# A change to a kernel

A Trainium2 kernel in raw Bass. Each change is traced through the code before it is run; then its result is given, and at the end why.

## The inputs

From the reference program:

~~~python
D_MODEL = 1024
BATCH = 1
SEQ = 512
DEPTH = 1
RWKV_HEADS = 8
RWKV_HEAD = 64
RWKV_W = RWKV_HEADS * RWKV_HEAD
DIFF_HEADS = 4
DIFF_QK = 64
DIFF_V = 2 * DIFF_QK
DIFF_W = DIFF_HEADS * DIFF_V
MIX_W = RWKV_W + DIFF_W
DECAY_LORA = 64
ICLR_LORA = 64
GATE_LORA = 160
RWKV_COLS = [RWKV_W, RWKV_W, RWKV_W, DECAY_LORA, ICLR_LORA, GATE_LORA]
SHIFT_COLS = sum(RWKV_COLS)
DIFF_COLS = [DIFF_HEADS * 2 * DIFF_QK, DIFF_HEADS * 2 * DIFF_QK, DIFF_W]
PROJ_W = SHIFT_COLS + sum(DIFF_COLS)
D_FF = 2816
FFN_RES = 0.5
Q_BLOCK = 128
NORM_EPS = 1e-6
GN_EPS = 64e-5
SUBLN_EPS = 1e-5
_first_inputs = first_inputs
_narrow_inputs = first_inputs
GRID_W = 64
CTX_LEN = 256
D_CONV = 1024
CONV_WIDTH = 31
N_HEADS = 8
QK_NOPE = 128
QK_ROPE = 64
V_DIM = 128
Q_LORA = 384
KV_LORA = 256
ROPE_THETA = 10000.0
ATTN_SCALE = (QK_NOPE + QK_ROPE) ** -0.5
D_FF_2 = ((8 * D_MODEL // 3 + 255) // 256) * 256
EPS = 1e-6
_OFF_Q = 2 * D_CONV
_OFF_KV = _OFF_Q + Q_LORA
_OFF_KR = _OFF_KV + KV_LORA
def setup_inputs(seed=0):
    out = dict(first_inputs(seed))
    for name, value in second_inputs(seed + 1).items():
        if name != "x":
            out[name + "_2"] = value
    for name, value in third_inputs(seed + 2).items():
        if name != "x":
            out[name + "_3"] = value
    return out
def setup_inputs(seed=0):
    import zlib
    import numpy as np
    out = dict(_drawn_inputs(seed))
    spreads = {}
    factors = {'g_q_2': 3.362,
     'g_kv_2': 3.874,
     'ln1_g_3': 2.697,
     'p_3': 5.81,
     'ln1_b_3': 6.504,
     'ple_gate_w_3': 8.0,
     'ple_proj_w_3': 5.798}
    for name, (base, spread) in spreads.items():
        noise = np.random.default_rng([zlib.crc32(name.encode()), seed]).standard_normal(out[name].shape)
        drawn = base * np.exp(spread * noise) if base else spread * noise
        out[name] = __import__('jax').numpy.asarray(drawn.astype(out[name].dtype))
    for name, factor in factors.items():
        out[name] = (out[name] * factor).astype(out[name].dtype)
    return out
~~~

## The kernel

This version passes the check below. Parts that the changes do not touch are left out, as marked.

~~~python
import itertools
from contextlib import ExitStack, contextmanager
import concourse.bass as bass
from concourse import mybir
F32 = mybir.dt.float32
F32R = mybir.dt.float32r
ALU = mybir.AluOpType
ACT = mybir.ActivationFunctionType
AX = mybir.AxisListType
P = 128
SEQ = 512
TT = SEQ // P
CTX = 256
KEYS = CTX + SEQ
D = 1024
DT = D // P
RAW = 3
SPLIT = 3
# ... lines 19 to 30 left out
POOLS = (2, 4, 8, 16)
# ... lines 32 to 40 left out
]
VEC = {}
NVEC = 0
for _name, _n in VEC_COLS:
# ... lines 45 to 51 stand in the diff
STACK = 16512
PERSISTENT = (STACK + 4 * (3 * RAW * CHUNK + NVEC + len(MATS) * P + 4 + 2 * DT + 48 + 16 + DT * SEQ) + 95) // 32 * 32
SEM_SETS = (200, 224)
MACRO_SETS = (104, 152)
# ... lines 56 to 58 left out
def stage(nc, *names):
    first = SEM_SETS[_uses[0] % 2]
    _uses[0] += 1
    with ExitStack() as ctx:
        sems = [ctx.enter_context(nc.semaphore(n, first + i)) for i, n in enumerate(names)]
        with nc.Block() as block:
            yield (block, *sems)
        nc.gpsimd.sem_clear(range(first, first + len(names)))
class Macro:
# ... lines 68 to 94 left out
def bcast_mid(ap, n):
    return ap.rearrange("p (a m) -> p a m", a=1).broadcast_to([ap.shape[0], n, ap.shape[1]])
# ... lines 97 to 120 left out
def linear(k, n, unroll, entries, evac_act, evac_dve, banks=4, sems=(), pool=None, credits=()):
    g0 = k.chunk
    k.chunk += n
    with stage(k.nc, "acc_free", *sems) as (block, acc_free, *more):
        S = Kit()
        S.acc_free = acc_free
        S.more = more
        @block.sync
        def _(sp):
            for c in range(g0, g0 + n):
                next_load(k, sp, c)
        @block.scalar
        def _(act):
            for i in range(n):
                next_hi(k, act, g0 + i)
                evac_act(act, i // unroll, i % unroll, S)
        @block.vector
        def _(dve):
            dve.sem_inc(acc_free, banks)
            for name, first in credits:
                dve.sem_inc(more[sems.index(name)], first)
            for i in range(n):
                next_lo(k, dve, g0 + i)
                evac_dve(dve, i // unroll, i % unroll, S)
        if pool is not None:
            @block.gpsimd
            def _(gp):
                pool(gp, S)
# ... lines 149 to 169 left out
def dense(k, n_out, kt, h, evac_act, evac_dve, sems=(), banks=4, pool=None, credits=()):
# ... lines 171 to 180 left out
        def at(eng, j, b, S):
            if b % per == per - 1:
                fl = b // per
                evac(eng, j * tiles + fl, j * (tiles // 2) + fl // 2, fl % banks, S)
        return at
    linear(k, n_out * per, unroll, entries, wrap(evac_act), wrap(evac_dve), banks, sems, pool,
# ... lines 187 to 189 left out
class Background:
    def __init__(self, k, ctx, n, h, banks, evac_act, evac_dve, first=104):
        self.k, self.n, self.h, self.banks = k, n, h, banks
        self.evac_act, self.evac_dve = evac_act, evac_dve
        self.g0, self.at = k.chunk, 0
        k.chunk += n
        self.left, self.passed = (ctx.enter_context(k.nc.semaphore(name, first + i))
                                  for i, name in enumerate(("background_left", "background_passed")))
    def gaps(self, *counts):
        out = []
        for c in counts:
            end = min(8 * self.n, self.at + c)
            out.append(range(self.at, end))
            self.at = end
        return out
# ... lines 205 to 208 left out
    def sp(self, sp, gaps):
        for gap in gaps:
            for i in self.ended(gap):
                next_load(self.k, sp, self.g0 + i)
    def pe(self, pe, gap):
        for s in gap:
            i, t = s // 8, s % 8
            if t == 0:
                pe.wait_ge(self.k.split_ready, self.g0 + i + 1)
                if i >= len(self.banks):
                    pe.wait_ge(self.left, i - len(self.banks) + 1)
# ... lines 220 to 223 left out
    def act(self, act, gap):
        for i in self.ended(gap):
            next_hi(self.k, act, self.g0 + i)
            self.evac_act(act, i, self)
    def dve(self, dve, gap):
        for i in self.ended(gap):
            next_lo(self.k, dve, self.g0 + i)
            self.evac_dve(dve, i, self)
class Idle:
    def gaps(self, *counts):
        return [range(0)] * len(counts)
    def sp(self, sp, gaps):
        pass
    def pe(self, pe, gap):
        pass
    def act(self, act, gap):
        pass
    def dve(self, dve, gap):
        pass
# ... lines 243 to 246 left out
def norm(k, src, nt, n, width, eps, gain, dst, shift=None, center=False, scale_x=None):
    split = isinstance(dst, tuple)
    names = ("sq_ready", "sq_used", "sum_ready", "log_ready", "rstd_ready", "mean_ready", "centred",
             "scaled", "shifted", "hi_ready", "lo_ready")
    with ExitStack() as ctx:
        sq = ctx.enter_context(k.nc.sbuf_tensor(k.name("sq"), [P, 2, n], F32))
        val = ctx.enter_context(k.nc.sbuf_tensor(k.name("val"), [P, 2, n], F32))
# ... lines 254 to 317 left out
def swiglu(k, h, mid):
    with ExitStack() as ctx:
        sg = ctx.enter_context(k.nc.sbuf_tensor(k.name("sg"), [P, 2, SEQ], F32))
# ... lines 321 to 342 left out
        def _(dve):
            dve.scalar_tensor_tensor(dst[:, :, :], y[:, :, :], half, dst[:, :, :],
                                     ALU.mult, ALU.add).then_inc(added, 1)
# ... lines 346 to 348 left out
        def _(act):
            for t in range(nt):
                act.activation(dst[0][:, t0 + t, :], src[:, t, :], ACT.Copy).then_inc(hi_ready, 1)
        @block.vector
        def _(dve):
            for t in range(nt):
                dve.wait_ge(hi_ready, t + 1)
                dve.tensor_tensor(dst[1][:, t0 + t, :], src[:, t, :], dst[0][:, t0 + t, :].bitcast(F32),
                                  ALU.subtract).then_inc(lo_ready, 1)
# ... lines 358 to 368 left out
class Feed:
    def __init__(self, k, m, x, gain, h, sq, tmp, rs, bank):
        self.k, self.x, self.gain, self.h, self.sq, self.tmp, self.rs = k, x, gain, h, sq, tmp, rs
        self.bank = bank
        self.hi, self.lo, self.sq_ready = m.sem("feed_hi"), m.sem("feed_lo"), m.sem("feed_sq_ready")
        self.sq_used, self.logged, self.rs_ready = m.sem("feed_sq_used"), m.sem("feed_log"), m.sem("feed_rs")
# ... lines 375 to 384 left out
        act.activation(self.rs, self.tmp, ACT.Exp, scale=-0.5).then_inc(self.rs_ready, 1)
# ... lines 386 to 406 left out
class Factor:
    def __init__(self, k, m, x, sq, tmp, rs, bank, eps=1e-6):
        self.k, self.x, self.sq, self.tmp, self.rs, self.bank, self.eps = k, x, sq, tmp, rs, bank, eps
        self.sq_ready, self.sq_used = m.sem("factor_sq_ready"), m.sem("factor_sq_used")
        self.logged, self.rs_ready = m.sem("factor_log"), m.sem("factor_rs")
# ... lines 412 to 420 left out
        act.activation(self.rs, self.tmp, ACT.Exp, scale=-0.5).then_inc(self.rs_ready, 1)
    pe_square = Feed.pe_square
class Copies:
    def __init__(self, k, m, tiles, h):
        self.k, self.tiles, self.h = k, tiles, h
        self.hi, self.lo = m.sem("copy_hi"), m.sem("copy_lo")
# ... lines 427 to 443 left out
    def __init__(self, k, m, feed, mid, sg, up):
        self.k, self.feed, self.mid, self.sg, self.up = k, feed, mid, sg, up
        self.g0 = k.chunk
        k.chunk += 2 * FFT
        self.gated, self.silu, self.upped = m.sem("gated"), m.sem("silu_ready"), m.sem("upped")
        self.prod, self.mid_hi, self.mid_lo = m.sem("prod_ready"), m.sem("mid_hi"), m.sem("mid_lo")
    def sp(self, sp):
        for i in range(2 * FFT):
            next_load(self.k, sp, self.g0 + i)
# ... lines 453 to 496 left out
    def __init__(self, k, m, tiles, rows, ring, free):
        self.k, self.tiles, self.rows, self.ring, self.free = k, tiles, rows, ring, free
        self.c_landed, self.c_ready, self.used = m.sem("c_landed"), m.sem("c_ready"), m.sem("mod_used")
        self.landed = [m.sem("mod_landed0"), m.sem("mod_landed1")]
# ... lines 501 to 507 left out
    def sp(self, sp, i):
        if i == 0:
            sp.wait_ge(self.k.chunk_done, self.free)
            sp.dma_start(self.rows, self.k.c_rows).then_inc(self.c_landed, 16)
            self.load(sp, 0)
            self.load(sp, 1)
        elif i >= 3:
            self.load(sp, i - 1)
    def act(self, act):
        act.wait_ge(self.c_landed, 16)
        act.activation(self.rows, self.rows, ACT.Silu).then_inc(self.c_ready, 1)
# ... lines 519 to 536 left out
    def __init__(self, k, m, kt, src, gain, x, y, sq, acc, tmp, a, bank, lead=None, src_ready=None,
                 free=(), mod=None):
        self.k, self.kt, self.src, self.gain, self.x, self.y = k, kt, src, gain, x, y
        self.sq, self.acc, self.tmp, self.a, self.bank = sq, acc, tmp, a, bank
# ... lines 541 to 547 left out
    def sp(self, sp):
        for i in range(DT * self.per):
            next_load(self.k, sp, self.g0 + i)
            if self.mod:
                self.mod.sp(sp, i)
# ... lines 553 to 581 left out
        last = DT * self.per - 1
# ... lines 583 to 604 left out
        act.activation(self.a, self.tmp, ACT.Exp, scale=-0.5).then_inc(self.a_ready, 1)
# ... lines 606 to 614 left out
    def dve(self, dve):
        for i in range(DT * self.per):
            next_lo(self.k, dve, self.g0 + i)
            if self.mod:
                self.mod.dve(dve, i)
            if i % self.per == 0 and i:
                self.dve_sum(dve, i // self.per - 1)
# ... lines 622 to 636 left out
    def __init__(self, k, m, feed, rw, pj, late, rest):
        self.k, self.feed, self.rw, self.pj, self.late, self.rest = k, feed, rw, pj, late, rest
        self.g0 = k.chunk
        k.chunk += SHIFTED
        self.left, self.late_ready, self.mixed = m.sem("left_bank"), m.sem("late_ready"), m.sem("mixed")
    def sp(self, sp):
        for i in range(SHIFTED):
            next_load(self.k, sp, self.g0 + i)
# ... lines 645 to 679 left out
def fold(k, l):
    return k.mats[:, MAT["fold0"] + l // 2, 64 * (l % 2):64 * (l % 2) + 64]
def invert(k, at, xt, tmp, bg=Idle(), slices=(0, 0), pairs=4):
    nc = k.nc
    with ExitStack() as ctx:
        block, m0_ready, masked, t_done, t_copied, x_done, x_added, xt_added, xt_begun = ctx.enter_context(stage(
            nc, "m0_ready", "masked", "t_done", "t_copied", "x_done", "x_added", "xt_added", "xt_begun"))
        width = 64 * pairs
        split = lambda ap: ap.rearrange("p (a n) -> p a n", a=pairs)
        x, t, m = ([tmp[:, 2 * i + g, 0:width] for g in range(2)] for i in range(3))
        eye = k.mats[:, MAT["eye"], 0:64]
        tx, out = [k.ps[:, g, 0:width] for g in range(2)], [k.ps[:, 2 + g, 0:width] for g in range(2)]
        blocks = [(slice(64 * b, 64 * b + 64), slice(64 * p, 64 * p + 64)) for p in range(pairs) for b in range(2)]
        levels = 6
        gaps = bg.gaps(*slices * (levels - 1))
        @block.sync
        def _(sp):
            bg.sp(sp, gaps)
# ... lines 698 to 766 left out
def transpose_tiles(k, pairs):
    with stage(k.nc, "turned", "copied") as (block, turned, copied):
        jobs = [(src, dst, T) for src, dst in pairs for T in range(TT)]
# ... lines 770 to 779 left out
        def _(act):
            for n, (src, dst, T) in enumerate(jobs):
                act.wait_ge(turned, n + 1)
                act.activation(dst[:, T, :], k.ps[:, n % 4, :], ACT.Copy).then_inc(copied, 1)
# ... lines 784 to 797 left out
        def _(pe):
            pe.wait_ge(prod, 2)
            pe.matmul(k.ps[:, 4, 0:2], mat(k, "ones"), lam[:, 0:2], start=True, stop=True).then_inc(summed, 1)
            for T in range(TT):
                for c in range(4):
                    mm = pe.transpose(k.ps[:, T, c * P:(c + 1) * P], v[:, c, T * P:(T + 1) * P], mat(k, "ident"))
                mm.then_inc(turned, 1)
        @block.scalar
        def _(act):
            act.wait_ge(summed, 1)
            act.activation(lam[:, 2:4], k.ps[:, 4, 0:2], ACT.Exp).then_inc(exped, 1)
            for T in range(TT):
                act.wait_ge(turned, T + 1)
                act.activation(vt[:, T, :], k.ps[:, T, :], ACT.Copy).then_inc(copied, 1)
class DiffAttention:
    JOBS = [(h, i) for h in range(4) for i in range(TT)]
    STEPS = 2 * len(JOBS) + 2
    def __init__(self, k, ctx, q, kk, vt, yd, s, pt, st, neg_lam):
        self.k, self.q, self.kk, self.vt, self.yd = k, q, kk, vt, yd
        self.s, self.pt, self.st, self.neg_lam = s, pt, st, neg_lam
        self.at = 0
# ... lines 819 to 823 left out
    def gaps(self, *counts):
        out = []
        for c in counts:
            end = min(self.STEPS, self.at + c)
            out.append(range(self.at, end))
            self.at = end
        return out
    def sp(self, sp, gaps):
        pass
    def pe(self, pe, gap):
        k, jobs = self.k, self.JOBS
        for step in gap:
            n = step // 2
            if step % 2 == 0:
# ... lines 838 to 846 left out
                if n < len(jobs):
                    h, i = jobs[n]
                    w = (i + 1) * P
                    if n:
                        pe.wait_ge(self.masked, 2 * n)
# ... lines 852 to 865 left out
    def dve(self, dve, gap):
        k, s, st = self.k, self.s, self.st
        for step in gap:
# ... lines 869 to 872 left out
            if step % 2 == 0:
# ... lines 874 to 876 left out
                for c in range(2):
# ... lines 878 to 880 left out
                    dve.tensor_tensor(s[:, e, w - P:w], k.ps[:, 4 + c, w - P:w], mat(k, "after"),
                                      ALU.add).then_inc(self.masked, 1)
                for c in range(2):
                    e = 2 * (n % 2) + c
                    dve.wait_ge(self.masked, 2 * n + c + 1)
# ... lines 886 to 905 left out
    def act(self, act, gap):
        k, jobs, s, st = self.k, self.JOBS, self.s, self.st
        for step in gap:
# ... lines 909 to 929 left out
def rwkv_prepare(k, rw, v_tok, sig, iclr, kk, sq, th, lora, pc, w65, i65, p65, q65, one65, lora_d, bg):
    wa, r, key, v = rw[:, 0, :], rw[:, 3:7, :], rw[:, 7:11, :], rw[:, 11:15, :]
    ch = lambda ap: ap.rearrange("p (a n) -> p a n", n=64)
    flat = lambda t: t[:, :, :].rearrange("p a n -> p (a n)")
    gaps = bg.gaps(12, 24, 24, 9, 9, 9, 9)
    names = ("loaded", "turned", "v_kept", "tanh_ready", "up_done", "sig_ready", "kk_ready", "sq_ready", "sum_ready",
             "clamped", "log_ready", "inv_ready", "kk_done", "init")
    more = ("w_ready", "iw_ready", "p_ready", "ip_ready", "t1", "key_ready", "rk_ready", "bonus", "b1", "done")
    with ExitStack() as ctx:
# ... lines 939 to 944 left out
        def _(sp):
            sp.dma_start(lora[:, :], lora_d).then_inc(loaded, 16)
            bg.sp(sp, gaps)
        @block.tensor
        def _(pe):
# ... lines 950 to 956 left out
            pe.wait_ge(v_kept, TT)
# ... lines 958 to 978 left out
        def _(act):
            act.activation(th[:, :], wa[0:64, :], ACT.Tanh).then_inc(tanh_ready, 1)
            for T in range(TT):
                act.wait_ge(turned, T + 1)
                act.activation(v_tok[:, T, :], k.ps[:, T, :], ACT.Copy).then_inc(v_kept, 1)
# ... lines 984 to 1009 left out
        def _(dve):
            for c in range(4):
                dve.tensor_scalar(kk[:, c, :], key[:, c, :], col(k, "k_k", c), None, ALU.mult).then_inc(kk_ready, 1)
# ... lines 1013 to 1028 left out
            for c in range(4):
# ... lines 1030 to 1033 left out
                dve.scalar_tensor_tensor(key[:, c, :], sq[:, c, :], 1.0, key[:, c, :], ALU.add,
# ... lines 1035 to 1037 left out
                dve.scalar_tensor_tensor(sq[:, c, :], r[:, c, :], col(k, "r_k", c), key[:, c, :],
# ... lines 1039 to 1052 left out
                dve.tensor_tensor(ch(r[:, c, :]), ch(r[:, c, :]), p65[:, :, 1:65], ALU.mult).then_inc(done, 1)
                dve.tensor_copy(pc[:, c, :], p65[:, :, 64:65].rearrange("p a n -> p (a n)")).then_inc(done, 1)
                dve.wait_ge(ip_ready, c + 1)
                dve.tensor_tensor(ch(iclr[:, c, :]), ch(iclr[:, c, :]), q65[:, :, 1:65], ALU.mult).then_inc(done, 1)
                dve.tensor_tensor(ch(key[:, c, :]), ch(key[:, c, :]), q65[:, :, 1:65], ALU.mult).then_inc(done, 1)
# ... lines 1058 to 1123 stand in the diff
    r, gate, bonus, out = rw[:, 3:7, :], rw[:, 7:11, :], rw[:, 11:15, :], rw[:, 3:7, :]
    with macro(nc, first=104, counted=False) as m:
        (zeroed, as_ready, r0_ready, u_done, u_ready, s_done, sum_ready, s_ready, y_done, y_half, y_ready,
         loaded, sig_ready, squared, bank_full, bank_left, diff_log, diff_rs, biased,
# ... lines 1128 to 1132 left out
        block = m.block
        AS, U = (0, 5), (1, 6)
        def rows(j):
            return slice(64 * (j % 2), 64 * (j % 2) + 64)
        def cols(f):
            return slice(256 * f, 256 * f + 256)
        def head(h):
            return h // 2, slice(64 * (h % 2), 64 * (h % 2) + 64), slice(h * 64, h * 64 + 64)
        def beside(pe, j):
# ... lines 1142 to 1155 left out
        def _(sp):
            sp.dma_start(g_up[:, :, :], g_up_d.rearrange("p (a n) -> p a n", a=2)).then_inc(loaded, 16)
            sp.wait_ge(loaded, 16)
        @block.gpsimd
        def _(gp):
            for c in range(4):
                gp.tensor_tensor(sq_d[:, c, :], yd[:, c, :], yd[:, c, :], ALU.mult).then_inc(squared, 1)
        @block.tensor
        def _(pe):
            for j in range(8):
                tp, T, tk = rows(j), j // 2, slice(64 * j, 64 * j + 64)
                S = s2[:, j % 2, :, :]
# ... lines 1168 to 1184 left out
                if j < 7:
                    for h in range(8):
                        c, hp, hc = head(h)
                        pe.matmul(k.ps[hp, 2, c * 64:c * 64 + 64], k_tok[tp, T, hc], v_tok[tp, T, hc],
                                  start=h < 2, stop=False, skip_group_check=True)
                    for h in range(8):
                        c, hp, hc = head(h)
# ... lines 1192 to 1204 left out
                for h in range(8):
                    c, hp, hc = head(h)
# ... lines 1207 to 1219 left out
        def _(act):
# ... lines 1221 to 1227 left out
            for j in range(8):
# ... lines 1229 to 1234 left out
                if j == 0:
                    act.activation(rw[:, 1, :], rw[:, 1, :], ACT.Sigmoid).then_inc(sig_ready, 1)
                    act.activation(rw[0:32, 2, :], rw[0:32, 2, :], ACT.Sigmoid).then_inc(sig_ready, 1)
# ... lines 1238 to 1256 left out
        def _(dve):
# ... lines 1258 to 1276 left out
            for j in range(8):
# ... lines 1278 to 1290 left out
                for q in range(2):
                    hp, o = slice(64 * q, 64 * q + 64), slice(64 * q, 64 * q + 64)
                    if j:
                        dve.wait_ge(s_ready, 2 * j - 1 + q)
                    dve.tensor_tensor(tmp[hp, :, :], k.ps[hp, 2, 0:256].rearrange("p (a n) -> p a n", n=64),
                                      s2[hp, j % 2, :, o], ALU.add).then_inc(sum_ready, 1)
                for q in range(2):
                    hp, o = slice(64 * q, 64 * q + 64), slice(64 * q, 64 * q + 64)
# ... lines 1299 to 1326 left out
def mixer(k, rw, qkv, yd, bg, rs, lora_d, g_up_d):
    nc = k.nc
    q, kk_d, v_d = qkv[:, 0:4, :], qkv[:, 4:8, :], qkv[:, 8:12, :]
    four = lambda name, kb: at(k, name, kb, [P, 4, SEQ])
    v_tok, sig, b_t, a_t, sq = (four(n, kb) for n, kb in (
        ("v_tok", 30), ("sig", 94), ("b_t", 102), ("a_t", 110), ("sq", 118)))
    lora, th, pc = at(k, "lora", 130.5, [P, 512]), at(k, "th", 132.5, [64, SEQ]), at(k, "pc", 134.5, [P, 4, 8])
    w65, i65, p65, q65, one65 = (at(k, n, kb, [P, 8, 65]) for n, kb in (
        ("w65", 138), ("i65", 140.0625), ("p65", 142.125), ("q65", 126), ("one65", 128.0625)))
    rwkv_prepare(k, rw, v_tok, sig, b_t, a_t, sq, th, lora, pc, w65, i65, p65, q65, one65, lora_d, bg)
    assert bg.at == 8 * bg.n
# ... lines 1338 to 1351 stand in the diff
    g_up = at(k, "g_up", 138, [P, 2, 512])
    transpose_tiles(k, [(b_t, b_tok), (rw[:, 7:11, :], k_tok)])
    rwkv_scan_and_finish(k, rw, a_t, pc, v_tok, b_tok, k_tok, xt, arb, rv, y, yd, lam, g_up, g_up_d,
                         at(k, "state", 70, [P, 2, 4, P]), at(k, "r0", 74, [P, 512]), at(k, "u", 76, [P, 512]),
                         at(k, "sum", 78, [P, 4, 64]), four("sq_d", 102), four("lg_y", 54), four("sq_y", 62),
                         four("yg", 86))
def at(k, name, kb, shape, dtype=F32):
    return k.nc.alloc_sbuf_tensor_at(k.name(name), shape, dtype, offset=k.arena + int(kb * 1024))
def parts(k, name, kb, n):
    return at(k, name + "_hi", kb, [P, n, SEQ], F32R), at(k, name + "_lo", kb + 2 * n, [P, n, SEQ], F32R)
def block_rings(k):
    sg, up, sq = (at(k, n, kb, [P, 2, SEQ]) for n, kb in (("sg", 120), ("up", 124), ("sq", 128)))
    acc, a, rs = (at(k, n, kb, [P, SEQ]) for n, kb in (("acc", 132), ("a", 134), ("rs", 136)))
    return sg, up, sq, acc[:, :], a[:, :], rs[:, :]
def first_feed_forward(k, x, vecs, mats, x_t, rw, hm):
# ... lines 1367 to 1374 left out
    with macro(nc) as m:
# ... lines 1376 to 1386 left out
        def _(sp):
# ... lines 1388 to 1393 left out
            sp.dma_start(k.mats[:, 0:2, :], ms[:, 0:2, :]).then_inc(ones_in, 16)
# ... lines 1395 to 1397 left out
            sp.dma_start(k.mats[:, 2:, :], ms[:, 2:, :]).then_inc(mats_in, 16)
# ... lines 1399 to 1406 left out
        def _(gp):
            for i, e in enumerate((1e-6, 64e-5, 1e-5, 10.397207708399179)):
                gp.memset(k.epsb[:, i:i + 1], e).then_inc(eps_made, 1)
# ... lines 1410 to 1451 left out
        def _(pe):
            pe.wait_ge(ones_in, 16)
            glu.pe(pe)
            down.pe(pe)
            proj.pe(pe)
# ... lines 1457 to 1477 left out
        def _(sp):
            mixed.sp(sp)
            glu.sp(sp)
            down.sp(sp)
# ... lines 1482 to 1512 left out
        def _(pe):
            mixed.pe(pe)
            glu.pe(pe)
            down.pe(pe)
            for t in range(DT):
                factor.pe_square(pe, t)
    return rs
def first_block(k, x, vecs, mats, x_t, lora_d, g_up_d):
    nc = k.nc
    with nc.sbuf_tensor("arena_place", [P, 144 * 256], F32), ExitStack() as ctx:
        rw, qkv, hm = at(k, "rw", 0, [P, 15, SEQ]), at(k, "qkv", 38, [P, 12, SEQ]), parts(k, "hm", 62, DT)
        rs = first_feed_forward(k, x, vecs, mats, x_t, rw, hm)
        def dve_evac(dve, i, bg):
            dve.wait_ge(k.chunk_done, bg.g0 + i + 1)
            dve.tensor_tensor(qkv[:, i, :], bg.bank(i), rs, ALU.mult).then_inc(bg.left, 1)
        bg = Background(k, ctx, 12, hm, (6, 7), nothing, dve_evac, 196)
# ... lines 1529 to 1559 left out
class Shift:
    def __init__(self, k, m, x, gain, shift, rs, val, h):
        self.k, self.x, self.gain, self.shift, self.rs, self.val, self.h = k, x, gain, shift, rs, val, h
        self.val_ready, self.hi, self.lo = m.sem("shift_val"), m.sem("shift_hi"), m.sem("shift_lo")
# ... lines 1564 to 1590 left out
        def _(sp):
            sp.dma_start(cx[:, :, :], ctx_d.rearrange("p (t n) -> p t n", n=CTX)).then_inc(landed, 16)
            for i in range(32):
                next_load(k, sp, g0 + i)
                if i == 3:
                    sp.dma_start(x_saved, x[:, :, :]).then_inc(saved, 16)
            sp.wait_ge(saved, 16)
        @m.block.gpsimd
        def _(gp):
            gp.memset(u[:, :, 0:HALO], 0.0).then_inc(zeroed, 1)
            gp.memset(u[:, :, HALO + SEQ:], 0.0).then_inc(zeroed, 1)
# ... lines 1602 to 1694 left out
    bank = lambda o: k.ps[:, ring[o % 6], :]
# ... lines 1696 to 1722 left out
        def _(sp):
            sp.dma_start(table[:, :, :], rope_d.rearrange("p (a n) -> p a n", a=2)).then_inc(table_in, 16)
            for i in range(16):
                next_load(k, sp, g0 + i)
            sp.wait_ge(table_in, 16)
# ... lines 1728 to 1962 left out
        jobs = [(h, i) for h in range(8) for i in range(TT)]
# ... lines 1964 to 2044 left out
def scaled_by(k, other, dst, more=None):
# ... lines 2046 to 2063 left out
        hc = at(k, "hc_hi", 112, [P, DT, CTX], F32R), at(k, "hc_lo", 120, [P, DT, CTX], F32R)
# ... lines 2065 to 2090 left out
    sq, rs_c, tmp = at(k, "conv_sq", 22, [P, 4, SEQ]), at(k, "conv_factor", 30, [P, SEQ]), at(k, "conv_log", 32, [P, SEQ])
# ... lines 2092 to 2103 left out
        def _(sp):
            for i in range(24):
                next_load(k, sp, g0 + i)
                if i == 0:
                    sp.wait_ge(copies.lo, DT)
                    sp.dma_start(x[:, :, :], x_saved).then_inc(x_in, 16)
            sp.wait_ge(x_in, 16)
# ... lines 2111 to 2254 left out
    sg, up, sq, acc, a, _ = block_rings(k)
# ... lines 2256 to 2272 left out
        def _(sp):
            for c in range(g0, gp0 + 4):
                next_load(k, sp, c)
        @m.block.gpsimd
        def _(gp):
            gp.wait_ge(k.chunk_done, gp0)
            gp.memset(pool_in[:, :, 0:16], 0.0).then_inc(zeroed, 1)
# ... lines 2280 to 2419 left out
        block, sq_ready, sum_ready, log_ready, rs_ready, done = ctx.enter_context(
            stage(k.nc, "sq_ready", "sum_ready", "log_ready", "rs_ready", "done"))
        gaps = bg.gaps(*[slices] * (n_tiles // 4))
        @block.sync
        def _(sp):
            bg.sp(sp, gaps)
# ... lines 2426 to 2482 left out
    steps = list(itertools.accumulate(w.bit_length() - 1 for w in POOLS))
# ... lines 2484 to 2487 left out
        zeroed, step, diff, d_hi, d_lo, pool_done, pool_left = (
            m.sem(n) for n in ("zeroed", "step", "pool_diff", "d_hi", "d_lo", "pool_done", "pool_left"))
# ... lines 2490 to 2496 left out
        def _(sp):
            for c in range(b0, b0 + 34):
                next_load(k, sp, c)
            sp.wait_ge(mixed, DT)
            sp.dma_start(mix_d, mix[:, :, :]).then_inc(mix_saved, 16)
# ... lines 2502 to 2677 left out
                dve.tensor_tensor(d[:, i, 0:16], src[:, pad:pad + 16], k.mats[:, MAT["count"], 16 * i:16 * i + 16],
                                  ALU.mult).then_inc(plus, 1)
# ... lines 2680 to 2756 left out
        gaps = bg.gaps(*slices)
        @block.sync
        def _(sp):
            bg.sp(sp, gaps)
# ... lines 2761 to 2773 left out
                gp.tensor_tensor(four(di), four(dec), bcast_mid(mat(k, "incl"), 4), ALU.mult)\
                  .then_inc(incl_ready, 1)
                gp.wait_ge(incl_ready, n + 1)
                gp.tensor_tensor(four(dec), four(dec), bcast_mid(mat(k, "strict"), 4), ALU.mult)\
# ... lines 2778 to 2839 left out
    def __init__(self, k, m, x, sq, mean, rs, eps):
        self.k, self.x, self.sq, self.mean, self.rs, self.eps = k, x, sq, mean, rs, eps
        self.mean_done, self.mean_ready, self.centred = m.sem("mean_done"), m.sem("mean_ready"), m.sem("centred")
        self.sq_ready, self.sq_used = m.sem("ln_sq_ready"), m.sem("ln_sq_used")
        self.logged, self.rs_ready = m.sem("ln_log"), m.sem("ln_rs")
    def pe_mean(self, pe, t, bank):
        mm = pe.matmul(self.k.ps[:, bank, :], mat(self.k, "ones"), self.x[:, t, :], start=t == 0, stop=t == DT - 1)
# ... lines 2847 to 2869 left out
def delta_scan_and_close(k, q, key, k_tok, v_tok, xt, attn, beta, egc, egl, o, gate, h, mix_d, p_d, out, bg, slices):
# ... lines 2871 to 2877 left out
    half = FF3T // 2
# ... lines 2879 to 2884 left out
    both = lambda b, rows: k.ps[rows, b:b + 2, :].rearrange("p a (h n) -> p (a h) n", n=P)
# ... lines 2886 to 2889 left out
    gaps = bg.gaps(*slices * 8)
# ... lines 2891 to 2897 left out
    with macro(k.nc, 150) as m:
# ... lines 2899 to 3161 left out
        def _(dve):
# ... lines 3163 to 3190 left out
            dve.wait_ge(bg.left, bg.n)
# ... lines 3192 to 3278 left out
def deltanet(k, qkv, h, pool_in, gate, mix_d, p_d, out):
    nc = k.nc
    q, key, v = qkv[:, 0:8, :], qkv[:, 8:16, :], qkv[:, 16:24, :]
    with ExitStack() as ctx:
# ... lines 3283 to 3286 left out
        def act_evac(act, i, bg):
            if i == 0:
                act.wait_ge(mix_saved, 16)
            if i < 8:
                act.activation(gate[:, i, :], bg.bank(i), ACT.Silu).then_inc(bg.left, 1)
            else:
                act.activation(bg.bank(i), bg.bank(i), ACT.Sigmoid).then_inc(bg.passed, 1)
        def dve_evac(dve, i, bg):
            if i >= 8:
                dve.wait_ge(bg.passed, i - 7)
                dve.tensor_tensor(gate[:, i - 8, :], gate[:, i - 8, :], bg.bank(i), ALU.mult).then_inc(bg.left, 1)
        k_tok, v_tok = at(k, "k_tok", 80, [P, TT, D]), at(k, "v_tok", 96, [P, TT, D])
        branches_front(k, h, qkv, pool_in, gate, k_tok, v_tok, beta, nbeta, g, egc, ekg, egl, mix_d, mix_saved)
        bg = Background(k, ctx, 16, h, (6, 7), act_evac, dve_evac)
        attn, xt = at(k, "attn", 112, [P, 8, TT, 64]), at(k, "xt", 120, [P, 8, TT, 64])
        a_t = [v[:, n // 2, 256 * (n % 2):256 * (n % 2) + 256] for n in range(4)]
# ... lines 3303 to 3318 left out
def bass_three_blocks(nc, wstream, vecs, mats, x_t, lora, g_up, c_rows, wmod, ctx_t, rope_t, p_t, out):
# ... lines 3320 to 3327 left out
    with ExitStack() as ctx:
        sb = lambda n, s, d=F32: ctx.enter_context(nc.sbuf_tensor(n, s, d))
        k.ps = ctx.enter_context(nc.psum_tensor("ps", [P, 8, 512], F32))
# ... lines 3331 to 3334 left out
        k.chunk_done, k.hi_ready, k.split_ready = (
            ctx.enter_context(nc.semaphore(n, 252 + i)) for i, n in enumerate(("chunk_done", "w_hi_ready", "w_split")))
        k.vecs = sb("vecs", [P, NVEC])
        k.mats = sb("mats", [P, len(MATS), P])
# ... lines 3339 to 3341 left out
        k.half = sb("half_gains", [P, 2 * DT])
# ... lines 3343 to 3348 left out
        with stage(nc, "stream_end") as (block, _):
            @block.sync
            def _(sp):
                last = k.chunk + SPLIT + RAW
                for s in range(RAW):
                    sp.wait_ge(k.landed[s], 16 * len(range(s, last, RAW)))
# ... lines 3355 to 3385 left out
def _matrices():
# ... lines 3387 to 3389 left out
    m = {
        "ident": i == j, "ones": np.ones((P, P)), "ones64": same,
        "strict": same & (i < j), "incl": same & (i <= j), "strictT": same & (i > j),
        "after": np.where(j > i, NEG, 0.0),
        "swap": (i ^ 16) == j,
        "count": np.ones((P, 1)) * np.concatenate(
            [1.0 / np.minimum(np.arange(1, 17), w) for w in POOLS] + [np.zeros(64)])[None, :],
# ... lines 3397 to 3402 stand in the diff
    return np.stack([np.asarray(m[n], np.float32) for n in MATS], 1).reshape(P, -1)
def _rope_table():
    import numpy as np
    d, t = np.arange(P) % 64, np.arange(SEQ)
    inv = np.float32(10000.0) ** (-np.arange(0, 32, 2, dtype=np.float32) / np.float32(32))
    pos = np.where((d < 32)[:, None], t // 64, t % 64).astype(np.float32)
    ang = pos * inv[d % 16][:, None]
    sign = np.where(d & 16, 1.0, -1.0).astype(np.float32)[:, None]
    return np.concatenate([np.cos(ang), np.sin(ang) * sign], 1).astype(np.float32)
def _stream(i, stop):
# ... lines 3413 to 3415 left out
    if stop > 1:
        w = g("w_in")
        rw, df = w[:, :1824], w[:, 1824:]
        s += _dense(np.concatenate([rw[:, 1536:1664], rw[:, 1664:1824],
                                    np.zeros((D, 96), np.float32)], 1))
        s += _dense(rw[:, :1536]) + _dense(df) + _dense(g("w_o"))
# ... lines 3422 to 3503 left out
~~~

## The check

Each version is built for the chip and then run in the instruction-level simulator with its race detector on. The run must end, and the outputs must be finite and agree with the reference within bounds. A version can fail by a data race, a semaphore race, a deadlock, NaN or inf, wrong values, a read of memory that it has not written, or a refusal by the build. The simulator fills memory that was never written with NaN and refuses most reads of bytes that still belong to an earlier tile. The race detector takes semaphore waits and drains, with what follows from them, as order. Queue order serves between TensorE's matmuls and transposes, except in the row-tile case below; on another engine it does not order a compute instruction's write after an earlier compute instruction's read, whatever the distance. It also counts as data races, when nothing orders them, two engines on one PSUM bank and 32-partition quadrant, reads included; two matmuls from different row tiles of one tiling mode into one bank and quadrant; and two Pool instructions in which different Q7 cores both read or both write the same 16 partitions, the cores being counted from each operand's start partition. A wait on an engine's compute instruction covers its earlier compute instructions. Most reads of SBUF or PSUM bytes last written under another tensor's name are refused, padding included.

## Change 1, to the kernel above

~~~diff
--- before.py
+++ after.py
@@ -45,7 +45,7 @@
     VEC[_name] = NVEC
     NVEC += _n
 MATS = ["ident", "ones", "ones64", "strict", "incl", "strictT", "after",
-        "eye", "fold0", "fold1", "fold2", "swap", "count"]
+        "eye", "fold0", "fold1", "fold2", "swap", "count", "halves"]
 MAT = {n: i for i, n in enumerate(MATS)}
 class Kit:
     pass
@@ -1058,66 +1058,191 @@
                 dve.wait_ge(bonus, c + 1)
                 dve.tensor_tensor(v[:, c, :], v[:, c, :], k.ps[:, c, :], ALU.mult).then_inc(done, 1)
                 bg.dve(dve, gaps[3 + c])
-def rwkv_matrices(k, c, rw, a_t, b_t, v_tok, at, arb, rv, y, bg, slices):
+class Inverses:
+    PAIRS, LEVELS = 4, 6
+    STEPS = 2 * LEVELS - 1
+    BLOCKS = [(slice(64 * b, 64 * b + 64), slice(64 * p, 64 * p + 64)) for p in range(PAIRS) for b in range(2)]
+    def __init__(self, k, at, xt, tmp, at_ready, sems):
+        self.k, self.at, self.xt, self.at_ready = k, at, xt, at_ready
+        (self.masked, self.t_done, self.t_copied, self.x_done, self.x_added, self.xt_added, self.xt_begun) = sems
+        self.x, self.t, self.m = ([tmp[:, 2 * i + g, :] for g in range(2)] for i in range(3))
+        self.tx, self.out = ([k.ps[:, 2 + g, 256 * i:256 * i + 256] for g in range(2)] for i in range(2))
+    def twelve(self, c, l, g):
+        return 12 * c + 2 * l + g + 1
+    def ten(self, c, l, g):
+        return 10 * c + 2 * l + g - 1
+    def added(self, c, l, g):
+        return 10 * c + 2 * l + g + 1
+    def split(self, ap):
+        return ap.rearrange("p (a n) -> p a n", a=self.PAIRS)
+    def gp(self, gp, c):
+        k, split = self.k, self.split
+        eye = k.mats[:, MAT["eye"], 0:64]
+        for l in range(self.LEVELS):
+            for g in range(2):
+                if l == 0:
+                    gp.wait_ge(self.at_ready, 8 * c + 4 * g + 4)
+                    if c:
+                        gp.wait_ge(self.t_done, self.twelve(c - 1, self.LEVELS - 1, g))
+                else:
+                    gp.wait_ge(self.t_done, self.twelve(c, l - 1, g))
+                if l == 1:
+                    gp.wait_ge(self.xt_begun, 2 * c + g + 1)
+                gp.tensor_tensor(split(self.m[g]), split(self.at(c, g)), bcast_mid(fold(k, l), self.PAIRS), ALU.mult)\
+                  .then_inc(self.masked, 1)
+                if l == 0:
+                    gp.wait_ge(self.masked, self.twelve(c, 0, g))
+                    gp.tensor_tensor(split(self.xt(c, g)), split(self.m[g]), bcast_mid(eye, self.PAIRS), ALU.add)\
+                      .then_inc(self.xt_begun, 1)
+    def pe(self, pe, c, step):
+        k, l = self.k, (step + 1) // 2
+        for g in range(2):
+            m, x, t, tx, out, xt = self.m[g], self.x[g], self.t[g], self.tx[g], self.out[g], self.xt(c, g)
+            if step == 0:
+                pe.wait_ge(self.masked, self.twelve(c, 0, g))
+                if c:
+                    pe.wait_ge(self.xt_added, self.ten(c - 1, self.LEVELS - 1, g))
+                for o, r in self.BLOCKS:
+                    mm = pe.matmul(tx[o, r], m[o, r], k.mats[o, MAT["ident"], o], start=True, stop=True)
+                mm.then_inc(self.t_done, 1)
+            elif step % 2:
+                pe.wait_ge(self.masked, self.twelve(c, l, g))
+                pe.wait_ge(self.x_added, self.added(c, l - 1, g))
+                if l > 1:
+                    pe.wait_ge(self.xt_added, self.ten(c, l - 1, g))
+                for o, r in self.BLOCKS:
+                    mm = pe.matmul(tx[o, r], m[o, r], x[o, r], start=True, stop=True)
+                mm.then_inc(self.t_done, 1)
+            else:
+                pe.wait_ge(self.t_copied, self.ten(c, l, g))
+                if l == 1:
+                    pe.wait_ge(self.xt_begun, 2 * c + g + 1)
+                for o, r in self.BLOCKS:
+                    if l < self.LEVELS - 1:
+                        pe.matmul(tx[o, r], xt[o, r], t[o, r], start=True, stop=True)
+                    mm = pe.matmul(out[o, r], t[o, r], xt[o, r], start=True, stop=True)
+                mm.then_inc(self.x_done, 1)
+    def act(self, act, c, step):
+        if step % 2 == 0:
+            return
+        l = (step + 1) // 2
+        for g in range(2):
+            act.wait_ge(self.t_done, self.twelve(c, l, g))
+            if l > 1:
+                act.wait_ge(self.x_done, self.ten(c, l - 1, g))
+            elif c:
+                act.wait_ge(self.x_done, self.ten(c - 1, self.LEVELS - 1, g))
+            act.activation(self.t[g], self.tx[g], ACT.Copy).then_inc(self.t_copied, 1)
+    def dve(self, dve, c, step):
+        if step % 2:
+            return
+        l, split = step // 2, self.split
+        for g in range(2):
+            x, xt = self.x[g], self.xt(c, g)
+            if l == 0:
+                dve.wait_ge(self.t_done, self.twelve(c, 0, g))
+                dve.tensor_tensor(split(x), split(self.tx[g]), bcast_mid(self.k.mats[:, MAT["eye"], 0:64], self.PAIRS),
+                                  ALU.add).then_inc(self.x_added, 1)
+                continue
+            dve.wait_ge(self.x_done, self.ten(c, l, g))
+            if l < self.LEVELS - 1:
+                dve.wait_ge(self.x_added, self.added(c, l - 1, g))
+                dve.tensor_tensor(x, x, self.tx[g], ALU.add).then_inc(self.x_added, 1)
+            if l > 1:
+                dve.wait_ge(self.xt_added, self.ten(c, l - 1, g))
+            dve.tensor_tensor(xt, xt, self.out[g], ALU.add).then_inc(self.xt_added, 1)
+def rwkv_matrices_and_inverses(k, rw, a_t, b_t, v_tok, tri, arb, rv, y, xt, tmp, diff):
     r, key = rw[:, 3:7, :], rw[:, 7:11, :]
     am = rw[:, 0, :].rearrange("p (a n) -> p a n", a=2)
-    jobs = [(q, T) for q in range(2) for T in range(TT)]
-    names = ("mats_ready", "am_ready", "at_ready", "arb_ready", "v_ready", "kept")
-    with stage(k.nc, *names) as (block, mats_ready, am_ready, at_ready, arb_ready, v_ready, kept):
-        gaps = bg.gaps(*slices * 4)
+    jobs = [(c, q, T) for c in range(4) for q in range(2) for T in range(TT)]
+    last = len(jobs)
+    halves = k.mats[:, MAT["halves"], :]
+    names = ("mats_ready", "at_ready", "arb_ready", "v_ready", "kept")
+    more = ("masked", "t_done", "t_copied", "x_done", "x_added", "xt_added", "xt_begun")
+    with stage(k.nc, *names, *more) as (block, mats_ready, at_ready, arb_ready, v_ready, kept, *sems):
+        inv = Inverses(k, lambda c, g: tri[c % 2][:, g, :],
+                       lambda c, g: xt[:, 2 * c + g, :, :].rearrange("p a n -> p (a n)"), tmp, at_ready, sems)
+        beside = ((0,), (1,), (), (2,), (3,), (), (4,), (5,), (), (6,), (7,), (), (8,), (9,), (10,), ())
+        begin, middle, end = (1, 1, 1, 2, 1, 1, 1, 2), (1, 0, 1, 0, 1, 1, 0, 1), (1, 1, 1, 1, 1, 0, 1, 1, 1, 0, 1)
+        gaps = diff.gaps(*begin, *middle * 3, *end)
+        def steps(n, half):
+            return [] if n < 8 else beside[2 * (n % 8) + half]
         def products(pe, n):
-            q, T = jobs[n]
+            c, q, T = jobs[n]
             ps, hp, tk = k.ps[:, n % 2, :], slice(64 * q, 64 * q + 64), slice(T * P, T * P + P)
             if n >= 2:
-                pe.wait_ge(arb_ready, 2 * (n - 1))
-            for m, (left, right) in enumerate(((key, a_t), (key, r), (b_t, a_t), (b_t, r))):
-                mm = pe.matmul(ps[:, m * P:m * P + P], left[hp, c, tk], right[hp, c, tk],
-                               start=True, stop=True)
+                pe.wait_ge(kept, 2 * (n - 1))
+            for m, right in enumerate((a_t, r)):
+                pe.matmul(ps[:, m * P:m * P + P], key[hp, c, tk], right[hp, c, tk], start=True, stop=True)
+            for m, right in enumerate((a_t, r)):
+                for b in range(2):
+                    o, tb = slice(64 * b, 64 * b + 64), slice(T * P + 64 * b, T * P + 64 * b + 64)
+                    mm = pe.matmul(ps[o, 2 * P + 64 * m:2 * P + 64 * m + 64], b_t[hp, c, tb], right[hp, c, tb],
+                                   start=True, stop=True)
             mm.then_inc(mats_ready, 1)
-        @block.sync
-        def _(sp):
-            bg.sp(sp, gaps)
+        @block.gpsimd
+        def _(gp):
+            for c in range(4):
+                inv.gp(gp, c)
         @block.tensor
         def _(pe):
             products(pe, 0)
-            for n, (q, T) in enumerate(jobs):
-                if n + 1 < 8:
+            for n, (c, q, T) in enumerate(jobs):
+                if n + 1 < last:
                     products(pe, n + 1)
-                bg.pe(pe, gaps[n])
+                for step in steps(n, 0):
+                    inv.pe(pe, c - 1, step)
+                diff.pe(pe, gaps[n])
                 hp, hc = slice(64 * q, 64 * q + 64), slice(c * P + 64 * q, c * P + 64 * q + 64)
-                pe.wait_ge(am_ready, n + 1)
-                if n >= 2:
-                    pe.wait_ge(kept, 2 * (n - 1))
-                pe.matmul(k.ps[:, 2 + n % 2, 0:64], am[:, n % 2, 0:P], v_tok[:, T, hc],
-                          start=True, stop=True)
-                pe.matmul(k.ps[hp, 2 + n % 2, P:2 * P], v_tok[:, T, hc], am[:, n % 2, P:2 * P],
+                pe.wait_ge(arb_ready, n + 1)
+                pe.matmul(k.ps[:, n % 2, 0:64], am[:, n % 2, 0:P], v_tok[:, T, hc], start=True, stop=True)
+                pe.matmul(k.ps[hp, n % 2, 64:64 + P], v_tok[:, T, hc], am[:, n % 2, P:2 * P],
                           start=True, stop=True).then_inc(v_ready, 1)
+                for step in steps(n, 1):
+                    inv.pe(pe, c - 1, step)
+            for step in range(inv.STEPS):
+                inv.pe(pe, 3, step)
+                diff.pe(pe, gaps[last + step])
         @block.vector
         def _(dve):
-            for n, (q, T) in enumerate(jobs):
+            for n, (c, q, T) in enumerate(jobs):
                 ps = k.ps[:, n % 2, :]
                 dve.wait_ge(mats_ready, n + 1)
                 if n >= 2:
                     dve.wait_ge(v_ready, n - 1)
                 dve.tensor_tensor(am[:, n % 2, :], ps[:, 0:2 * P],
                                   k.mats[:, MAT["strict"]:MAT["incl"] + 1, :].rearrange("p a n -> p (a n)"),
-                                  ALU.mult).then_inc(am_ready, 1)
-                for b in range(2):
-                    o = slice(64 * b, 64 * b + 64)
-                    dve.tensor_tensor(at[o, q, 64 * T:64 * T + 64], ps[o, 2 * P + 64 * b:2 * P + 64 * b + 64],
-                                      k.mats[o, MAT["strict"], o], ALU.mult).then_inc(at_ready, 1)
-                    dve.tensor_tensor(arb[o, 2 * c + q, T, :], ps[o, 3 * P + 64 * b:3 * P + 64 * b + 64],
-                                      k.mats[o, MAT["incl"], o], ALU.mult).then_inc(arb_ready, 1)
-                bg.dve(dve, gaps[n])
+                                  ALU.mult)
+                if T == 0 and c > 1:
+                    dve.wait_ge(sems[0], inv.twelve(c - 2, inv.LEVELS - 1, q))
+                dve.tensor_tensor(tri[c % 2][:, q, 64 * T:64 * T + 64], ps[:, 2 * P:2 * P + 64], halves[:, 0:64],
+                                  ALU.mult).then_inc(at_ready, 1)
+                dve.tensor_tensor(arb[:, 2 * c + q, T, :], ps[:, 2 * P + 64:3 * P], halves[:, 64:P],
+                                  ALU.mult).then_inc(arb_ready, 1)
+                for step in steps(n, 0):
+                    inv.dve(dve, c - 1, step)
+                diff.dve(dve, gaps[n])
+                for step in steps(n, 1):
+                    inv.dve(dve, c - 1, step)
+            for step in range(inv.STEPS):
+                inv.dve(dve, 3, step)
+                diff.dve(dve, gaps[last + step])
         @block.scalar
         def _(act):
-            for n, (q, T) in enumerate(jobs):
+            for n, (c, q, T) in enumerate(jobs):
                 hp, hc = slice(64 * q, 64 * q + 64), slice(c * P + 64 * q, c * P + 64 * q + 64)
-                bg.act(act, gaps[n])
+                for step in steps(n, 0):
+                    inv.act(act, c - 1, step)
+                diff.act(act, gaps[n])
                 act.wait_ge(v_ready, n + 1)
-                act.activation(rv[:, T, hc], k.ps[:, 2 + n % 2, 0:64], ACT.Copy).then_inc(kept, 1)
-                act.activation(y[hp, c, T * P:(T + 1) * P], k.ps[hp, 2 + n % 2, P:2 * P], ACT.Copy)\
+                act.activation(rv[:, T, hc], k.ps[:, n % 2, 0:64], ACT.Copy).then_inc(kept, 1)
+                act.activation(y[hp, c, T * P:(T + 1) * P], k.ps[hp, n % 2, 64:64 + P], ACT.Copy)\
                    .then_inc(kept, 1)
+                for step in steps(n, 1):
+                    inv.act(act, c - 1, step)
+            for step in range(inv.STEPS):
+                inv.act(act, 3, step)
+                diff.act(act, gaps[last + step])
 def rwkv_scan_and_finish(k, rw, a_t, pc, v_tok, b_tok, k_tok, xt, arb, rv, y, yd, lam, g_up, g_up_d,
                          s2, r0, u, tmp, sq_d, lg, sq, yg):
     nc = k.nc
@@ -1338,14 +1463,11 @@
     vt, s, pt, rv, y, arb, xt = (four("vt", 62), four("scores", 70), four("probs_t", 78), four("rv", 86),
                                  four("y", 94), at(k, "arb", 118, [P, 8, TT, 64]), at(k, "xt", 126, [P, 8, TT, 64]))
     lam, st = at(k, "lam", 135, [P, 8]), at(k, "softmax_stats", 135.25, [P, 4, 8])
-    tri, tmp = at(k, "at", 54, [P, 2, 256]), at(k, "inverse_tmp", 56, [P, 6, 256])
+    tri, tmp = [at(k, "at", kb, [P, 2, 256]) for kb in (54, 138)], at(k, "inverse_tmp", 56, [P, 6, 256])
     attention_prepare(k, v_d, vt, lam)
     with ExitStack() as ctx:
         diff = DiffAttention(k, ctx, q, kk_d, vt, yd, s, pt, st, lam[:, 5:6])
-        for c in range(4):
-            rwkv_matrices(k, c, rw, a_t, b_t, v_tok, tri, arb, rv, y, diff, (1, 0))
-            invert(k, [tri[:, g, :] for g in range(2)],
-                   [xt[:, 2 * c + g, :, :].rearrange("p a n -> p (a n)") for g in range(2)], tmp, diff, (1, 0))
+        rwkv_matrices_and_inverses(k, rw, a_t, b_t, v_tok, tri, arb, rv, y, xt, tmp, diff)
         assert diff.at == diff.STEPS
         nc.gpsimd.sem_clear(range(112, 125))
     b_tok, k_tok = four("b_tok", 54), four("k_tok", 62)
@@ -3397,6 +3519,7 @@
     }
     a, b = np.arange(P)[:, None] % 64, np.arange(64)[None, :]
     m["eye"] = np.concatenate([a == b, np.zeros((P, 64), bool)], 1)
+    m["halves"] = np.concatenate([a < b, a <= b], 1)
     part = lambda s: (a // (2 * s) == b // (2 * s)) & (a // s % 2 == 0) & (b // s % 2 == 1)
     for l in range(3):
         m[f"fold{l}"] = np.concatenate([part(1 << 2 * l), part(2 << 2 * l)], 1)
~~~

### Trace

1. Hunks in order.
- `MATS` gains `"halves"`: `k.mats` and `PERSISTENT` grow by 512 bytes per partition.
- `rwkv_matrices` is replaced by `Inverses` and `rwkv_matrices_and_inverses`: one stage, 12 semaphores, 32 jobs `(c, q, T)`. Products and the v matmuls share PSUM banks `n % 2`. The inverse uses banks 2 and 3, with `tx` in columns 0:256 and `out` in 256:512. `am_ready` is gone.
- `mixer`: `tri` becomes two tensors, at 54 and 138 KiB, and one call replaces the loop.
- `_matrices` fills `halves` with `a < b` and `a <= b`.

2. Counts. The stage takes 12 semaphores from 200 or 224, ending at 211 or 235, below 252. `begin` sums to 10, `middle` to 5 (times 3 gives 15) and `end` to 9. The total 34 equals `STEPS = 2 * 16 + 2`, over 8 + 24 + 11 = 43 gaps, and the highest index is `last + 10 = 42`. `beside` has 16 entries holding steps 0 to 10. Per c the increments are `masked` 12, `t_done` 12, `t_copied` 10, `x_done` 10, `xt_added` 10, `x_added` 2 + 8 = 10 and `xt_begun` 2. These match `twelve`, `ten` (l=1, g=0 gives 1; l=5, g=1 gives 10) and `added` (l=0, g=0 gives 1; l=4, g=1 gives 10).

3. Space and names. `tri[1]` takes 138 to 140 KiB, inside the 144 KiB arena and clear of `st` (135.25 KiB plus 128 bytes). VectorE writes each 64-column block of `tri[c % 2][:, q]` on all 128 partitions before GpSimd reads it at `at_ready >= 8c + 4g + 4`. The later `g_up` is loaded at 138 KiB in a later stage. `halves` arrives with `k.mats[:, 2:, :]`. The SBUF total cannot be formed from the printed lines.

4. Banks 0 and 1. Can `products(n)` overwrite bank `n % 2` under a reader? For n=2 it waits `kept >= 2`, both ScalarE copies of job 0. For n=31 it waits `kept >= 60`, job 29. VectorE's reads of job n precede `arb_ready >= n + 1`, which the v matmuls wait for, and that wait covers the earlier `am` write, which now has no increment. ScalarE reads after `v_ready >= n + 1`. The `am` rewrite waits `v_ready >= n - 1`. Within `products`, `key[hp]` and `b_t[hp]` start on the same partition `64q`, so one row position writes the bank. The v matmuls that follow use 128 rows and sit behind `arb_ready`.

5. Row tiles in `BLOCKS`. Block b reads rows `64b` and writes partitions `64b:64b+64`. The two row tiles reach different quadrants of the bank, so the row-tile rule is not met.

6. Banks 2 and 3, a middle level, l=2, c=0, g=0. TensorE step 3 waits `masked >= 5`, `x_added >= 3` and `xt_added >= 1`, so both VectorE reads of bank 2 from step 2 are done. ScalarE copies after `t_done >= 5`. Step 4 waits `t_copied >= 3`, and VectorE reads after `x_done >= 3`. The three engines take the bank in turn. The `start=True` writes to `tx` and `out` clear only bits and nothing accumulates, which the Trainium skill, "PSUM — Partial Sum Buffer", allows.

7. The turn from c to c+1. Step 0 waits `xt_added >= ten(c-1, 5, g)`, which is 9 for c=1, g=0, the last VectorE read of `out`. ScalarE's last read of `tx` is covered through `t_copied`, which step 10 waited for. VectorE's rewrite of `x[g]` waits `t_done >= 13`, after step 9's read on the TensorE queue. The rewrite of `t[g]` waits `x_done >= 9`.

8. `tri` reuse. At c=2, T=0, VectorE waits `masked >= twelve(0, 5, q) = 11 + q`, GpSimd's last read of `tri[0][:, q]`. That increment needs only `t_done` of level 4 for c=0, issued during jobs 8 to 15.

9. `m[g]` and `xt` on GpSimd. The level 0 add reads `m[g]` after `masked`, and the level 1 rewrite waits `xt_begun >= 2c + g + 1`. All GpSimd operands are SBUF and start at partition 0, so each core stays on its own partitions. VectorE's `xt` add at l=1 waits only `x_done >= ten(c, 1, g)`. TensorE waited `xt_begun` before that step, so the order follows through it. Each new VectorE instruction has at most one PSUM input, and its SBUF inputs start at partition 0.

10. Deadlock? TensorE order for job n is `products(n+1)`, half 0 steps, diff gap, v matmuls, half 1 steps. `products(n+1)` needs `kept` of job n-1. ScalarE reaches that copy after half 1 of job n-2, half 0 of job n-1 and gap n-1, all fed by TensorE work issued earlier.
- n=8: step 0 needs `masked >= 1`, which needs `at_ready >= 4`. The v matmuls need `arb` of job 8, which VectorE issues before its step 0. Step 1 needs `x_added >= 1`, which VectorE gives after `t_done >= 1`.
- n=9: half 1 is step 2 and needs `t_copied`, which ScalarE gives after `kept` of job 8.
- n=10: VectorE runs step 2 before `arb` of job 10, needing only TensorE's earlier step 2.
- n=14: step 9 needs step 8 on VectorE, placed after `arb` of job 14.
- n=15: step 10 needs ScalarE's step 9, placed after `kept` of job 14.
- GpSimd at c=1 needs `at_ready >= 12` for g=0, long met, and `at_ready >= 16` for g=1, which VectorE gives in job 15.

No cycle forms among the printed waits. The diff steps keep one gap order on all three engines; most of their waits are left out.

11. Bank clash with `DiffAttention`? The printed line reads banks `4 + c`. The removed stage used banks 0 to 3 beside it, and the new stage uses only 0 to 3. Its other bank lines are left out.

12. Values. The old `at[o, q]` was the diagonal 64-block of `b_tᵀ a_t` times `strict[o, o]`, which is i < j within the block. The new code computes that block directly into `ps[o, 256:320]` and multiplies by `halves[:, 0:64]`, where `p % 64 < j`. `arb` takes `ps[o, 320:384]` times `a <= b`, matching `incl`. For the inverse, `A = tri`. Step 0 gives `x = I + m0ᵀ` and `xt = I + m0`. An odd step gives `t = mᵀ x`. An even step gives `tx = xtᵀ t = x mᵀ x` and `out = tᵀ xt`, its transpose. `x` and `xt` stay transposes of each other across block sizes 1 to 16; the last level, block size 32, updates only `xt`. The doubling recursion is consistent, and its sign cannot be compared because the body of `invert` is left out.

13. Semaphore waits. Every new semaphore has a single incrementing engine, and every waited value is reached. The removed stage barriers are replaced by the waits in steps 4, 7 and 8.

14. Weighing. No printed access is unordered, and no count disagrees. The riskiest new access is TensorE writing `tx` and `out` in one bank that both ScalarE and VectorE read. It is closed by `pe.wait_ge(self.xt_added, self.ten(c, l - 1, g))`, by its c-1 form in step 0, and by the `x_added` and `t_copied` waits. The remaining risk lies in the 512 bytes of growth and in the omitted diff lines under denser gaps. The forecast is a pass.

Verdict before the run: it passes the check (chance of passing: 77 in 100).

### Result

The version passed the check. It also gave the right result on a Trainium2 chip.

## Why change 1 passed

A near version failed with a data race:

~~~text
PsumBankConflict: PSUM bank conflict (core 0): PE WRITE(ps) and the earlier DVE READ(ps) both use PSUM bank 0, partitions 0-31, and nothing orders them: the earlier instruction is DVE instruction #379 and engine PE is only synchronized with DVE instructions through #377.
Prior Instruction I-6041 : DVE TensorTensor out=[dt.float32@arb_40_4218_set:[[2048, 128], [1, 64]]] in=[dt.float32@ps_set+320:[[4096, 128], [1, 64]], dt.float32@mats_set+1728:[[1792, 128], [1, 64]]] op=AluOpType.mult  update:S[arb_ready]++1
[cut]
~~~

From that version to this one (the hunks that bear on the fault; 4 others are left out):

~~~diff
--- before.py
+++ after.py
@@ -1114,8 +1118,4 @@
                 if l == 1:
                     pe.wait_ge(self.xt_begun, 2 * c + g + 1)
-                    if c:
-                        pe.wait_ge(self.xt_added, self.ten(c - 1, self.LEVELS - 1, g))
-                else:
-                    pe.wait_ge(self.xt_added, self.ten(c, l - 1, g))
                 for o, r in self.BLOCKS:
                     if l < self.LEVELS - 1:
@@ -1158,7 +1158,7 @@
     last = len(jobs)
     halves = k.mats[:, MAT["halves"], :]
-    names = ("mats_ready", "am_ready", "at_ready", "arb_ready", "v_ready", "kept")
+    names = ("mats_ready", "at_ready", "arb_ready", "v_ready", "kept")
     more = ("masked", "t_done", "t_copied", "x_done", "x_added", "xt_added", "xt_begun")
-    with stage(k.nc, *names, *more) as (block, mats_ready, am_ready, at_ready, arb_ready, v_ready, kept, *sems):
+    with stage(k.nc, *names, *more) as (block, mats_ready, at_ready, arb_ready, v_ready, kept, *sems):
         inv = Inverses(k, lambda c, g: tri[c % 2][:, g, :],
                        lambda c, g: xt[:, 2 * c + g, :, :].rearrange("p a n -> p (a n)"), tmp, at_ready, sems)
@@ -1172,5 +1172,4 @@
             ps, hp, tk = k.ps[:, n % 2, :], slice(64 * q, 64 * q + 64), slice(T * P, T * P + P)
             if n >= 2:
-                pe.wait_ge(arb_ready, n - 1)
                 pe.wait_ge(kept, 2 * (n - 1))
             for m, right in enumerate((a_t, r)):
@@ -1196,5 +1195,5 @@
                 diff.pe(pe, gaps[n])
                 hp, hc = slice(64 * q, 64 * q + 64), slice(c * P + 64 * q, c * P + 64 * q + 64)
-                pe.wait_ge(am_ready, n + 1)
+                pe.wait_ge(arb_ready, n + 1)
                 pe.matmul(k.ps[:, n % 2, 0:64], am[:, n % 2, 0:P], v_tok[:, T, hc], start=True, stop=True)
                 pe.matmul(k.ps[hp, n % 2, 64:64 + P], v_tok[:, T, hc], am[:, n % 2, P:2 * P],
~~~

The change holds because PSUM banks are handed between engines whole. The rule comes from the check and from the Trainium skill, "PSUM — Partial Sum Buffer": two engines must not use one bank and quadrant unordered, even at disjoint columns.

The tightest place is bank `n % 2`, which now takes both `products` and the v matmuls. VectorE reads it three times per job: columns 0:256 for `am`, 256:320 for `tri`, 320:384 for `arb`. The v matmuls write columns 0:64 and 64:192, so by address only the `am` read matters. `pe.wait_ge(arb_ready, n + 1)` waits for the last of the three, which covers the earlier two.

The near version had `pe.wait_ge(am_ready, n + 1)` there. The message names the earlier instruction as the `arb` multiply, I-6041, reading `ps_set+320` in bank 0. It is DVE instruction #379, and PE is synchronized only through #377, two earlier, which matches the `am` multiply. The PE write is cut from the message, but the printed lines identify it. In that version `products` still waited `arb_ready >= n - 1`, which covers the last `arb` read of its bank. The write to bank 0 that sat behind `am_ready` alone is the v matmul of that job. In the removed `rwkv_matrices`, `am_ready` sufficed because those matmuls wrote bank `2 + n % 2`.

With `arb_ready` waited before the v matmuls, `kept >= 2 * (n - 1)` alone guards `products`, through `v_ready`.

The trace in hindsight. The forecast was right. Step 4 decided it: the v matmuls wait on `arb_ready >= n + 1`, which covers all three VectorE reads of bank `n % 2` and the `am` write. Step 14 named banks 2 and 3 as the riskiest access, whereas the near run failed on bank 0, which step 4 had closed without marking it as the tight spot. Steps 3, 10, 11 and 12 rested partly on left-out lines: the SBUF total, the `DiffAttention` waits and banks, and the body of `invert`. The result settles these: the 512 extra bytes fit, the new gap pattern runs to the end without a race, and the inverse agrees with the reference.

To carry over. When a change moves a matmul's output into a PSUM bank that another engine still reads, check that TensorE waits for that engine's last read of the bank and quadrant, not only for the read of the columns being overwritten.
